# Reworked TensorE warm-up matmuls at the start of the kernel: new ones operands (float32r and bfloat16), mixed shapes and strides, and their operand setup

A Trainium2 kernel in raw Bass, reviewed for correctness before it was run.

## The reference

~~~python
import math
import jax, jax.numpy as jnp
from jax import lax
import numpy as np
D_MODEL = 2048
BATCH = 1
SEQ = 256
DEPTH = 1
HEAD_DIM = 128
N_HEADS_TOTAL = D_MODEL // HEAD_DIM
N_HEADS_A = N_HEADS_TOTAL // 2
N_HEADS_B = N_HEADS_TOTAL - N_HEADS_A
DIFF_QK_DIM = HEAD_DIM // 2
WIDTH_A = N_HEADS_A * HEAD_DIM
WIDTH_B = N_HEADS_B * HEAD_DIM
MIX_WIDTH = WIDTH_A + WIDTH_B
IN_PROJ_WIDTH = 3 * WIDTH_A + 3 * WIDTH_B
DILATED_PATTERNS = ((128, 1), (512, 4), (2048, 16))
D_FF = -(-8 * D_MODEL // (3 * 256)) * 256
ROPE_THETA = 10000.0
RMS_EPS = 1e-6
Q_BLOCK = 128
def rmsnorm(x, g):
    xf = x.astype(jnp.float32)
    y = xf * lax.rsqrt(jnp.mean(xf * xf, axis=-1, keepdims=True) + RMS_EPS)
    return (y * g.astype(jnp.float32)).astype(x.dtype)
def rope(x, positions):
    e = x.shape[-1]
    half = e // 2
    inv = ROPE_THETA ** (-jnp.arange(half, dtype=jnp.float32) / half)
    ang = positions.astype(jnp.float32)[..., None] * inv
    ang = ang.reshape(ang.shape[:2] + (1,) * (x.ndim - 3) + (half,))
    cos, sin = jnp.cos(ang), jnp.sin(ang)
    xf = x.astype(jnp.float32)
    x1, x2 = xf[..., :half], xf[..., half:]
    return jnp.concatenate([x1 * cos - x2 * sin, x2 * cos + x1 * sin], axis=-1).astype(x.dtype)
def dilated_window_attention(q, k, v, window, dilation):
    B, S, H, E = q.shape
    n = window // dilation
    L = S // dilation
    nblk = -(-L // n)
    Lp = nblk * n
    def to_blocks(a):
        a = a.reshape(B, L, dilation, H, E)
        a = jnp.pad(a, ((0, 0), (0, Lp - L), (0, 0), (0, 0), (0, 0)))
        return a.reshape(B, nblk, n, dilation, H, E)
    def with_prev(a):
        prev = jnp.pad(a, ((0, 0), (1, 0), (0, 0), (0, 0), (0, 0), (0, 0)))[:, :-1]
        return jnp.concatenate([prev, a], axis=2)
    qb = to_blocks(q)
    kc = with_prev(to_blocks(k))
    vc = with_prev(to_blocks(v))
    s = jnp.einsum('bnqrhe,bnkrhe->bnrhqk', qb, kc).astype(jnp.float32)
    qi = jnp.arange(n)[:, None]
    kj = jnp.arange(2 * n)[None, :]
    dist = qi + n - kj
    band = (dist >= 0) & (dist <= n)
    blk = jnp.arange(nblk)[:, None, None]
    mask = band[None] & ((blk > 0) | (kj[None] >= n))
    s = jnp.where(mask[None, :, None, None], s, -jnp.inf)
    m = jnp.max(s, axis=-1, keepdims=True)
    p = jnp.exp(s - m)
    den = jnp.sum(p, axis=-1)
    o = jnp.einsum('bnrhqk,bnkrhe->bnqrhe', p, vc.astype(jnp.float32))
    o = o / den.transpose(0, 1, 4, 2, 3)[..., None]
    lse = (m[..., 0] + jnp.log(den)).transpose(0, 1, 4, 2, 3)
    o = o.reshape(B, Lp, dilation, H, E)[:, :L].reshape(B, S, H, E)
    lse = lse.reshape(B, Lp, dilation, H)[:, :L].reshape(B, S, H)
    return o, lse
def dilated_mixture_attention(q, k, v):
    outs, lses = [], []
    for window, dilation in DILATED_PATTERNS:
        o, lse = dilated_window_attention(q, k, v, window, dilation)
        outs.append(o)
        lses.append(lse)
    w = jax.nn.softmax(jnp.stack(lses, axis=0), axis=0)
    return jnp.sum(w[..., None] * jnp.stack(outs, axis=0), axis=0)
def differential_attention(q, k, v, lam):
    B, S, _, H, e = q.shape
    n_q = S // Q_BLOCK
    q_blocks = q.reshape(B, n_q, Q_BLOCK, 2, H, e).transpose(1, 0, 2, 3, 4, 5)
    kpos = jnp.arange(S)
    vf = v.astype(jnp.float32)
    def one_block(args):
        bi, qblk = args
        s = jnp.einsum('bqmhe,bkmhe->bmhqk', qblk, k).astype(jnp.float32)
        qpos = bi * Q_BLOCK + jnp.arange(Q_BLOCK)
        causal = kpos[None, :] <= qpos[:, None]
        s = jnp.where(causal, s, -jnp.inf)
        a = jax.nn.softmax(s, axis=-1)
        attn = a[:, 0] - lam * a[:, 1]
        return jnp.einsum('bhqk,bkhe->bqhe', attn, vf)
    out = lax.map(one_block, (jnp.arange(n_q), q_blocks))
    return out.transpose(1, 0, 2, 3, 4).reshape(B, S, H, v.shape[-1])
def first_inputs(seed: int = 0) -> dict:
    key = jax.random.key(seed)
    ks = jax.random.split(key, 20)
    f32 = jnp.float32
    def nrm(k, shape, scale):
        return jax.random.normal(k, shape, f32) * scale
    def gain(k):
        return 1.0 + nrm(k, (DEPTH, D_MODEL), 0.05)
    x = jax.random.normal(ks[0], (BATCH, SEQ, D_MODEL), f32)
    c = jax.random.normal(ks[1], (BATCH, D_MODEL), f32)
    offset = jax.random.randint(ks[2], (BATCH, 1), 0, 4096, dtype=jnp.int32)
    positions = offset + jnp.arange(SEQ, dtype=jnp.int32)[None, :]
    return {
        "x": x,
        "c": c,
        "positions": positions,
        "w_ada": nrm(ks[3], (DEPTH, D_MODEL, 6 * D_MODEL), 0.5 * D_MODEL ** -0.5),
        "b_ada": nrm(ks[4], (DEPTH, 6 * D_MODEL), 0.02),
        "g_pre_attn": gain(ks[5]),
        "w_in": nrm(ks[6], (DEPTH, D_MODEL, IN_PROJ_WIDTH), D_MODEL ** -0.5),
        "g_out_a": 1.0 + nrm(ks[7], (DEPTH, HEAD_DIM), 0.05),
        "lambda_q1": nrm(ks[8], (DEPTH, DIFF_QK_DIM), 0.1),
        "lambda_k1": nrm(ks[9], (DEPTH, DIFF_QK_DIM), 0.1),
        "lambda_q2": nrm(ks[10], (DEPTH, DIFF_QK_DIM), 0.1),
        "lambda_k2": nrm(ks[11], (DEPTH, DIFF_QK_DIM), 0.1),
        "g_subln_b": 1.0 + nrm(ks[12], (DEPTH, HEAD_DIM), 0.05),
        "w_out": nrm(ks[13], (DEPTH, MIX_WIDTH, D_MODEL), MIX_WIDTH ** -0.5),
        "g_post_attn": gain(ks[14]),
        "g_pre_ffn": gain(ks[15]),
        "w_gate": nrm(ks[16], (DEPTH, D_MODEL, D_FF), D_MODEL ** -0.5),
        "w_up": nrm(ks[17], (DEPTH, D_MODEL, D_FF), D_MODEL ** -0.5),
        "w_down": nrm(ks[18], (DEPTH, D_FF, D_MODEL), D_FF ** -0.5),
        "g_post_ffn": gain(ks[19]),
    }
def first_block(x, c, positions, w_ada, b_ada, g_pre_attn, w_in, g_out_a,
              lambda_q1, lambda_k1, lambda_q2, lambda_k2, g_subln_b, w_out,
              g_post_attn, g_pre_ffn, w_gate, w_up, w_down, g_post_ffn):
    B, S, _ = x.shape
    scale_a = HEAD_DIM ** -0.5
    scale_b = DIFF_QK_DIM ** -0.5
    for l in range(DEPTH):
        lambda_init = 0.8 - 0.6 * math.exp(-0.3 * l)
        mod = jax.nn.silu(c) @ w_ada[l] + b_ada[l]
        sh_a, sc_a, gt_a, sh_f, sc_f, gt_f = [m[:, None, :] for m in jnp.split(mod, 6, axis=-1)]
        h = rmsnorm(x, g_pre_attn[l]) * (1.0 + sc_a) + sh_a
        proj = h @ w_in[l]
        qa, ka, va, qb, kb, vb = jnp.split(proj, 6, axis=-1)
        qa = rope(qa.reshape(B, S, N_HEADS_A, HEAD_DIM), positions) * scale_a
        ka = rope(ka.reshape(B, S, N_HEADS_A, HEAD_DIM), positions)
        va = va.reshape(B, S, N_HEADS_A, HEAD_DIM)
        oa = dilated_mixture_attention(qa, ka, va).astype(x.dtype)
        oa = rmsnorm(oa, g_out_a[l])
        qb = rope(qb.reshape(B, S, 2, N_HEADS_B, DIFF_QK_DIM), positions) * scale_b
        kb = rope(kb.reshape(B, S, 2, N_HEADS_B, DIFF_QK_DIM), positions)
        vb = vb.reshape(B, S, N_HEADS_B, HEAD_DIM)
        lam = (jnp.exp(jnp.sum(lambda_q1[l].astype(jnp.float32) * lambda_k1[l].astype(jnp.float32)))
               - jnp.exp(jnp.sum(lambda_q2[l].astype(jnp.float32) * lambda_k2[l].astype(jnp.float32)))
               + lambda_init)
        ob = differential_attention(qb, kb, vb, lam).astype(x.dtype)
        ob = rmsnorm(ob, g_subln_b[l]) * (1.0 - lambda_init)
        mix = jnp.concatenate([oa.reshape(B, S, WIDTH_A), ob.reshape(B, S, WIDTH_B)], axis=-1)
        x = x + gt_a * rmsnorm(mix @ w_out[l], g_post_attn[l])
        h = rmsnorm(x, g_pre_ffn[l]) * (1.0 + sc_f) + sh_f
        f = (jax.nn.silu(h @ w_gate[l]) * (h @ w_up[l])) @ w_down[l]
        x = x + gt_f * rmsnorm(f, g_post_ffn[l])
    return x
MLSTM_HEADS = 8
MLSTM_QK_DIM = 128
MLSTM_V_DIM = 256
MLSTM_QK_WIDTH = MLSTM_HEADS * MLSTM_QK_DIM
MLSTM_V_WIDTH = MLSTM_HEADS * MLSTM_V_DIM
CHUNK = 64
CONV_WIDTH = D_MODEL
CONV_GROUPS = 16
CONV_K = 3
EPS = 1e-6
SPLIT_WIDTHS = (
    MLSTM_QK_WIDTH, MLSTM_QK_WIDTH,
    MLSTM_V_WIDTH, MLSTM_V_WIDTH, MLSTM_V_WIDTH,
    MLSTM_HEADS, MLSTM_HEADS,
    CONV_WIDTH, CONV_WIDTH, CONV_WIDTH, CONV_WIDTH,
    D_MODEL, D_MODEL,
)
IN_WIDTH = sum(SPLIT_WIDTHS)
def _split_offsets():
    offs, acc = [], 0
    for w in SPLIT_WIDTHS:
        offs.append(acc)
        acc += w
    return offs
def rms_norm(x, w):
    xf = x.astype(jnp.float32)
    y = xf * lax.rsqrt(jnp.mean(xf * xf, axis=-1, keepdims=True) + EPS)
    return (y * w.astype(jnp.float32)).astype(x.dtype)
def mlstm_chunkwise(q, k, v, i_pre, f_pre):
    f32 = jnp.float32
    bsz, s, h, dk = q.shape
    dv = v.shape[-1]
    nc = s // CHUNK
    def to_chunks(t):
        t = t.astype(f32).reshape((bsz, nc, CHUNK, h) + t.shape[3:])
        return jnp.moveaxis(t, (1, 3), (0, 2))
    qc = to_chunks(q) * (dk ** -0.5)
    kc = to_chunks(k)
    vc = to_chunks(v)
    log_i = to_chunks(i_pre)
    log_f = to_chunks(jax.nn.log_sigmoid(f_pre.astype(f32)))
    causal = jnp.tril(jnp.ones((CHUNK, CHUNK), dtype=bool))
    def step(carry, inp):
        c_state, n_state, m_state = carry
        qb, kb, vb, li, lf = inp
        b = jnp.cumsum(lf, axis=-1)
        g = b[..., -1]
        d_intra = b[..., :, None] - b[..., None, :] + li[..., None, :]
        d_intra = jnp.where(causal, d_intra, -jnp.inf)
        d_inter = b + m_state[..., None]
        m_row = jnp.maximum(d_inter, jnp.max(d_intra, axis=-1))
        w_intra = jnp.exp(d_intra - m_row[..., None])
        w_inter = jnp.exp(d_inter - m_row)
        scores = jnp.einsum('bhld,bhsd->bhls', qb, kb) * w_intra
        num = jnp.einsum('bhls,bhsv->bhlv', scores, vb) \
            + w_inter[..., None] * jnp.einsum('bhld,bhdv->bhlv', qb, c_state)
        den = jnp.sum(scores, axis=-1) + w_inter * jnp.einsum('bhld,bhd->bhl', qb, n_state)
        h_out = num / jnp.maximum(jnp.abs(den), jnp.exp(-m_row))[..., None]
        d_state = g[..., None] - b + li
        m_new = jnp.maximum(g + m_state, jnp.max(d_state, axis=-1))
        ws = jnp.exp(d_state - m_new[..., None])
        keep = jnp.exp(g + m_state - m_new)
        c_new = keep[..., None, None] * c_state + jnp.einsum('bhs,bhsd,bhsv->bhdv', ws, kb, vb)
        n_new = keep[..., None] * n_state + jnp.einsum('bhs,bhsd->bhd', ws, kb)
        return (c_new, n_new, m_new), h_out
    init = (jnp.zeros((bsz, h, dk, dv), f32), jnp.zeros((bsz, h, dk), f32), jnp.zeros((bsz, h), f32))
    _, hs = lax.scan(step, init, (qc, kc, vc, log_i, log_f))
    hs = jnp.moveaxis(hs, (0, 2), (1, 3))
    return hs.reshape(bsz, s, h, dv)
def causal_depthwise_conv(u, w):
    ch = u.shape[-1]
    return lax.conv_general_dilated(
        u, w[:, None, :].astype(u.dtype), window_strides=(1,), padding=[(CONV_K - 1, 0)],
        dimension_numbers=('NWC', 'WIO', 'NWC'), feature_group_count=ch)
def second_inputs(seed: int = 0) -> dict:
    key = jax.random.key(seed)
    ks = jax.random.split(key, 16)
    d = D_MODEL
    nrm = jax.random.normal
    x = nrm(ks[0], (BATCH, SEQ, d), jnp.float32)
    c = nrm(ks[1], (BATCH, d), jnp.float32)
    norm1_w = 1.0 + 0.05 * nrm(ks[2], (DEPTH, d), jnp.float32)
    w_ada = 0.3 * d ** -0.5 * nrm(ks[3], (DEPTH, d, 3 * d), jnp.float32)
    b_ada = 0.02 * nrm(ks[4], (DEPTH, 3 * d), jnp.float32)
    w_in = d ** -0.5 * nrm(ks[5], (DEPTH, d, IN_WIDTH), jnp.float32)
    b_in = 0.02 * nrm(ks[6], (DEPTH, IN_WIDTH), jnp.float32)
    offs = _split_offsets()
    f_off = offs[6]
    b_in = b_in.at[:, f_off:f_off + MLSTM_HEADS].add(jnp.linspace(3.0, 6.0, MLSTM_HEADS, dtype=jnp.float32))
    conv_w = CONV_K ** -0.5 * nrm(ks[7], (DEPTH, CONV_K, CONV_WIDTH), jnp.float32)
    headnorm_w = 1.0 + 0.05 * nrm(ks[8], (DEPTH, MLSTM_V_WIDTH), jnp.float32)
    w_proj_a = MLSTM_V_WIDTH ** -0.5 * nrm(ks[9], (DEPTH, MLSTM_V_WIDTH, d), jnp.float32)
    w_proj_b = CONV_WIDTH ** -0.5 * nrm(ks[10], (DEPTH, CONV_WIDTH, d), jnp.float32)
    w_out = d ** -0.5 * nrm(ks[11], (DEPTH, d, d), jnp.float32)
    normf_w = 1.0 + 0.05 * nrm(ks[12], (d,), jnp.float32)
    return {"x": x, "c": c, "norm1_w": norm1_w, "w_ada": w_ada, "b_ada": b_ada,
            "w_in": w_in, "b_in": b_in, "conv_w": conv_w, "headnorm_w": headnorm_w,
            "w_proj_a": w_proj_a, "w_proj_b": w_proj_b, "w_out": w_out, "normf_w": normf_w}
def second_block(x, c, norm1_w, w_ada, b_ada, w_in, b_in, conv_w, headnorm_w,
              w_proj_a, w_proj_b, w_out, normf_w):
    bsz, s, d = x.shape
    offs = _split_offsets()
    split_points = offs[1:]
    c_act = jax.nn.silu(c)
    for l in range(DEPTH):
        mod = c_act @ w_ada[l] + b_ada[l]
        shift, scale, gate = jnp.split(mod, 3, axis=-1)
        h = rms_norm(x, norm1_w[l]) * (1.0 + scale[:, None, :]) + shift[:, None, :]
        proj = h @ w_in[l] + b_in[l]
        (q, k, v, o, z_a, i_pre, f_pre, u, b_gate, c_gate, z_b, g_a, g_b) = \
            jnp.split(proj, split_points, axis=-1)
        h_a = mlstm_chunkwise(
            q.reshape(bsz, s, MLSTM_HEADS, MLSTM_QK_DIM),
            k.reshape(bsz, s, MLSTM_HEADS, MLSTM_QK_DIM),
            v.reshape(bsz, s, MLSTM_HEADS, MLSTM_V_DIM),
            i_pre, f_pre)
        h_a = jax.nn.sigmoid(o.astype(jnp.float32)).reshape(bsz, s, MLSTM_HEADS, MLSTM_V_DIM) * h_a
        h_a = rms_norm(h_a, headnorm_w[l].reshape(MLSTM_HEADS, MLSTM_V_DIM))
        h_a = h_a.reshape(bsz, s, MLSTM_V_WIDTH).astype(x.dtype) * jax.nn.silu(z_a)
        y_a = h_a @ w_proj_a[l]
        h_b = b_gate * causal_depthwise_conv(c_gate * u, conv_w[l])
        y_b = (h_b * jax.nn.silu(z_b)) @ w_proj_b[l]
        merged = jax.nn.sigmoid(g_a) * y_a + jax.nn.sigmoid(g_b) * y_b
        x = x + gate[:, None, :] * (merged @ w_out[l])
    return rms_norm(x, normf_w)
def setup_inputs(seed=0):
    out = dict(first_inputs(seed))
    for name, value in second_inputs(seed + 1).items():
        if name != "x":
            out[name + "_2"] = value
    return out
def reference(
    x, c, positions, w_ada, b_ada, g_pre_attn, w_in, g_out_a, lambda_q1, lambda_k1, lambda_q2,
    lambda_k2, g_subln_b, w_out, g_post_attn, g_pre_ffn, w_gate, w_up, w_down, g_post_ffn, c_2,
    norm1_w_2, w_ada_2, b_ada_2, w_in_2, b_in_2, conv_w_2, headnorm_w_2, w_proj_a_2, w_proj_b_2,
    w_out_2, normf_w_2,
):
    x = first_block(
        x, c, positions, w_ada, b_ada, g_pre_attn, w_in, g_out_a, lambda_q1, lambda_k1,
        lambda_q2, lambda_k2, g_subln_b, w_out, g_post_attn, g_pre_ffn, w_gate, w_up, w_down,
        g_post_ffn,
    )
    return second_block(
        x, c_2, norm1_w_2, w_ada_2, b_ada_2, w_in_2, b_in_2, conv_w_2, headnorm_w_2, w_proj_a_2,
        w_proj_b_2, w_out_2, normf_w_2,
    )
_drawn_inputs = setup_inputs
def setup_inputs(seed=0):
    import zlib
    import numpy as np
    out = dict(_drawn_inputs(seed))
    spreads = {}
    factors = {'g_pre_attn': 3.55,
     'g_out_a': 4.558,
     'lambda_q1': 4.378,
     'lambda_k1': 8.0,
     'lambda_q2': 200.0,
     'g_subln_b': 6.363,
     'g_post_attn': 3.449,
     'g_pre_ffn': 2.77,
     'g_post_ffn': 3.972,
     'norm1_w_2': 6.491,
     'b_ada_2': 5.319,
     'headnorm_w_2': 200.0,
     'lambda_k2': 3.005}
    for name, (base, spread) in spreads.items():
        noise = np.random.default_rng([zlib.crc32(name.encode()), seed]).standard_normal(out[name].shape)
        drawn = base * np.exp(spread * noise) if base else spread * noise
        out[name] = __import__('jax').numpy.asarray(drawn.astype(out[name].dtype))
    for name, factor in factors.items():
        out[name] = (out[name] * factor).astype(out[name].dtype)
    return out
~~~

## The kernel before

This version passed the check below.

Parts that the change does not touch are left out, as marked.

~~~python
import math
from collections import namedtuple
from contextlib import ExitStack
import numpy as np
import concourse.bass as bass
from concourse import mybir
F32 = mybir.dt.float32
F32R = mybir.dt.float32r
I32 = mybir.dt.int32
ALU = mybir.AluOpType
ACT = mybir.ActivationFunctionType
AX = mybir.AxisListType
RADD = bass.bass_isa.ReduceOp.add
P = 128
D = 2048
S = 256
NT = S // P
NK = D // P
HD = 128
NH = 8
QKD = 64
MIXW = NH * HD
D_FF = 5632
NKF = D_FF // P
MH = 8
MV = 256
GATES_AT = 8192
CONV_AT = 8208
GAB_AT = 16400
LAMBDA_INIT = 0.8 - 0.6 * math.exp(0.0)
EPS = 1e-6
BIG = 1e30
SQUARES_BOUND = 3.4028235e38 / 256
RAWS = 4
HLS = 4
OUT_BOUND = 1.9e19
ADA_CHUNKS, ADA_OF_C, ADA_FIRST = 144, 96, 32
GATE_AT = (32, 80, 128)
MOD_AT = (48, 96)
TWO_PI_1 = 6.28125
TWO_PI_2 = float(np.float32(np.floor((2 * math.pi - TWO_PI_1) * 2 ** 21) / 2 ** 21))
TWO_PI_3 = float(np.float32(2 * math.pi - TWO_PI_1 - TWO_PI_2))
ROUND = 1.5 * 2 ** 23
Q_K, V_AT, CONV, O_AT, Z_AT, GATE_B, GATE_A, PROJ_B, PROJ_A, OUT_2 = 0, 4, 8, 24, 28, 32, 36, 40, 44, 48
GROUPS_2 = 52
HALVES_2 = 8 * GROUPS_2
EVAC = 11
SWITCHES = {PROJ_B: 0, PROJ_A: 1, OUT_2: 2}
W_IN_COLS = [3072, 4096, 3584, 4608, 5120, 5632, 0, 1024, 512, 1536, 2048, 2560]
QK_GROUPS = [0, 1, 2, 3, 6, 7, 8, 9]
V_GROUPS = [4, 5, 10, 11]
W_OUT_CHUNKS = [(0, 2), (0, 3), (1, 2), (1, 3), (2, 2), (2, 3), (1, 0), (1, 1), (2, 0), (2, 1), (0, 0), (0, 1),
                (3, 0), (3, 1), (3, 2), (3, 3)]
EARLY = 4
DIRECT = (0, 1, 2, 3)
DIRECT_PAIRS = 6
ADA_BEHIND = list(range(20, 64))
ADA_ORDER = [*range(62), *range(64, 78), 62, 63, 78, 79, *range(80, 144)]
ADA_WITH_FFN = 76
UNITS_AT = 40
def first_half(h):
    if h < 8 * EARLY:
        n, g = divmod(h, EARLY)
    else:
        g, n = divmod(h, 8)
    return g, n, n == 0, n == 7
def first_bank(g):
    return 2 * g if g < EARLY else 2 * (g % 2)
def is_direct(h):
    if h >= 8 * EARLY:
# ... lines 71 to 75 left out
ROPE_AT = [31, 33, 35, 37, 59, 67, 75, 83]
QK_TURN_AT = [(32, 33), (34, 35), (37, 38), (39, 40), (58, 60), (66, 68), (74, 76), (82, 84)]
# ... lines 78 to 125 left out
SPLIT = (1, 2)
TURNS = [[(n, (u,)) for u in range(NT) for n in range(first)] + [(n, (0, 1)) for n in range(first, 8)] for first in SPLIT]
PARTS_BEFORE = 14
PARTS_SWITCH = PARTS_BEFORE + sum(len(order) for order in TURNS)
ROOT_OUT, ROOT_ROWS, ROOT_LAST = ((2, 4), (6, 8)), ((3, 5), (7, 9)), (10, 11)
# ... lines 131 to 135 left out
BLOCKS = [(a, b) for a in range(4) for b in range(4)]
# ... lines 137 to 193 left out
def first_body():
# ... lines 195 to 204 left out
    for c in range(16, 64):
        body.append(("W", c))
        body += [("A",)] * ADA_BEHIND.count(c)
    return body
def ffn_body():
# ... lines 210 to 236 left out
def build(nc, x, c_rows, pos_cols, smalls, lambda_q1, lambda_k1, lambda_q2, lambda_k2,
# ... lines 238 to 241 left out
    with ctx:
        ctx.enter_context(nc.allow_non_contiguous_dma(reason="256 positions as a column"))
        def sb(name, shape, dt=F32):
            return ctx.enter_context(nc.sbuf_tensor(name, shape, dt))
        def sem(name):
            return ctx.enter_context(nc.semaphore(name))
        PS = ctx.enter_context(nc.psum_tensor("PS", [P, 8, 512], F32))
        RAW = sb("RAW", [P, RAWS, 2048])
        HI = sb("HI", [P, HLS, 1024], F32R)
        LO = sb("LO", [P, HLS, 1024], F32R)
        XH = sb("XH", [P, NK, S], F32R)
        XL = sb("XL", [P, NK, S], F32R)
        X = sb("X", [P, NT, D])
        SMALLS = sb("SMALLS", [P, 514])
        COL, BCOL, IDENT, INV = SMALLS[:, 0:146], SMALLS[:, 146:290], SMALLS[:, 290:418], SMALLS[:, 418:514]
        COL2 = COL[:, 96:114]
        MOD = sb("MOD", [P, ADA_CHUNKS])
        SCALE = sb("SCALE", [P, NK])
        MIXC = sb("MIXC", [P, 2])
        ONES = sb("ONES", [P, 1])
        BIAS = sb("BIAS", [P, 2, 1024])
        C_ROW = BIAS[:].rearrange("p a b -> p (a b)")
        SMALL = sb("SMALL", [P, 224])
        WIFH = sb("WIFH", [P, NK, 16], F32R)
        WIFL = sb("WIFL", [P, NK, 16], F32R)
        READ = sb("READ", [P, 8 * EARLY])
        POSI = sb("POSI", [P, NT], I32)
        GATE_ROW = sb("GATE_ROW", [32, P])
        RF = 20880
        R = sb("R", [P, RF])
        max_dram = nc.dram_tensor("max_rows", [MH, S], F32, kind="Internal").ap()
        mod_dram = nc.dram_tensor("mod_rows", [1, len(GATE_AT) * D], F32, kind="Internal").ap()
        POSF, RSTD, SQ, MEANSQ, ROOT = (SMALL[:, n:n + 2] for n in (0, 2, 4, 6, 8))
        LDOT, LEXP, LAM = SMALL[:, 10:12], SMALL[:, 12:14], SMALL[:, 14:15]
        MCOL = SMALL[:, 16:48].rearrange("p (g u h) -> p g u h", g=2, u=NT)
        MSQ, MROOT = SMALL[:, 48:64], SMALL[:, 64:80]
        HSQ, HROOT = SMALL[:, 80:112], SMALL[:, 112:144]
        DEN_A, DEN_B = SMALL[:, 144:145], SMALL[:, 145:146]
        NEG = lambda sc, n=1: SMALL[:, 146 + sc % 8:146 + sc % 8 + n]
        DEN = lambda sc, n=1: SMALL[:, 154 + sc % 8:154 + sc % 8 + n]
        RB0 = lambda e: SMALL[:, 162 + 2 * (e % 4):164 + 2 * (e % 4)]
        RA0 = lambda i: SMALL[:, 16 + 2 * i:18 + 2 * i]
        SQG = SMALL[:, 48:56].rearrange("p (u g) -> p u g", u=NT)
        B_IF = SMALL[0:2 * MH, 176:177]
        GATE_COL = SMALL[:, 184:216]
        def region(at, *shape):
            n = int(np.prod(shape))
            assert at + n <= RF, (at, shape)
            v = R[:, at:at + n]
            if len(shape) == 2:
                return v.rearrange("p (a b) -> p a b", a=shape[0])
            if len(shape) == 3:
                return v.rearrange("p (a b c) -> p a b c", a=shape[0], b=shape[1])
            return v
        XN = region(0, NT, D)
        HT = region(4096, 4, 2 * S)
        JUNK = region(6144, 2048)
        C_ROW_2 = region(13312, 2048)
        ANG = region(16640, NT, 96)
        ANK = region(16832, NT, 96)
        LAMV = region(17120, 4, 64)
        LAMJ = region(17376, 64)
        VO = region(0, NT, 2048)
        XT = region(4096, NK, S)
        JUNKX = region(8192, 2048)
        WHOLE = region(8192, 4, 1024)
        JUNKD = region(8192, 1024)
        QT = [region(at + 1024 * n, 4, S) for at in (8192, 4096) for n in range(4)]
        PART = region(4096, NT, 512)
        MTB = region(8192, NH, S)
        GGA = region(10240, 2048)
        QKY = [region(12288 + 1024 * n, NT, 512) for n in range(2)]
        ROT = region(14336, 2, 512)
        JUNKW = region(14336, 2, 512)
        PX = region(15360, 4, 256)
        PT = region(16384, 8, 384)
        MASKA = region(19456, 384)
        MASKB = region(19840, 384)
        COS = region(20224, NT, 96)
        SIN = region(20416, NT, 96)
        OCB = region(20608, 2, HD)
        ONES_SQUARE = region(20608, P)
        C_IN = region(13312, 2048)[0:1, :]
        OCA = [region(14336 + 256 * n, NT, HD) for n in range(4)]
        GG = region(17024, 2048)
        YG = region(0, NT, D)
        FT = region(0, NKF, S)
        FG = region(11264, 2, 1024)
        QK2 = region(0, NT, 2048)
        V2 = region(4096, NT, MH * (MV + 1)).rearrange("p u (n e) -> p u n e", e=MV + 1)
        YT = region(8208, NK, S)
        CZ = region(12304, NT, 512)
        UC = region(13328, NT, 512)
        UCT = region(14352, 4, S)
        BG = region(15376, NT, 512)
        MASKM = region(16400, 384)
        MAXB = region(16784, MH, S)
        WX = region(18832, 384)
        PTM = region(19216, 384)
        ROWM = region(19600, S)[0:MH, :]
        QKT = region(19856, 512)
        CONV_Y = region(20368, 2, S)
        ROWB, ROWG, ROWE, ROWF, ROW0, ROW1 = (region(13328 + S * n, S)[0:MH if n != 1 else 2 * MH, :] for n in range(6))
        ROWR = ROWG[0:MH, :]
        WIF = region(15376, NK, 16)
        OT = region(12304, 2, NT, 512)
        GAB = region(12304, NT, 4096)
        HAT = lambda k: QK2[:, k % 4 // 2, 512 * (k // 4) + S * (k % 2):512 * (k // 4) + S * (k % 2) + S]
        GG2 = region(4096, 2048)
        NORMF = region(6144, 2048)
        POST2 = region(0, 2, NT, 512)
        JUNK2 = region(8208, 512)
        SQP = SMALL[:, 170:174].rearrange("p (u n) -> p u n", u=NT)
        SQ2 = SMALL[:, 176:184].rearrange("p (u i) -> p u i", u=NT)
        names = """small_in c_in x_in x_in_1 ms_0 root_0 rstd_0 xn_0 mixc_ready c_silu c_spread cact_ready attn_in pos_in mask_in cs_done angles_done lam_ready
            ada_step gate_ready gate_out c_2_in mod_ready first_rows hi_ready lo_ready half_used group_out
            sq_done ms_ready root_ready rstd_ready rows_normed src_t xt_out pair_t pair_out xh_ready x_ready
            act_chain dve_chain qk_out v_out qk_ready
            qk_t qt_ready s_done neg_ready exp_done t_ready scaled attn_ready r_ready pt_t pt_ready pv_done o_done oc_ready ssq_done
            head_ms head_root mix_rstd mix_ready mix_t mtb_ready part_out wo_sq wo_out y0_ready
            gg_in post_done
            f_silu f_ready f_t xs_hi xs_lo m_in wif_hi wif_lo if_done if_ready f_rows max_out max_in if_t neg_f soft_f
            sum_m en_ready if_cols mq_ready ms_done w_x w_e pm_ready mpv_done mo_done
            zb_silu conv_in conv_t conv_y conv_ready o_sig h_gated mssq m_ms m_root m_rstd z_silu
            ha_ready hat_ready gates_sig merged merge_t mt_ready rows_2 sq_2 x_normf normf_in out_ready last_ready out_done""".split()
        landed = [sem(f"landed{i}") for i in range(RAWS)]
        bias_in = [sem(f"bias_in{i}") for i in range(4)]
        s = namedtuple("Semaphores", names)(*[sem(n) for n in names])
        def wait(eng, which, value):
            if isinstance(value, int) and value <= 0:
                return
            eng.wait_ge(which, value)
        def chain(eng, which):
            count = [0]
            def link(ins):
                count[0] += 1
                ins.then_inc(which, 1)
                eng.wait_ge(which, count[0])
            return link
        FIRST_W = [it for it in secs["first"].items if it["kind"] == "W"]
        BIAS4 = BIAS[:].rearrange("p a b -> p (a b)").rearrange("p (a b) -> p a b", a=4)
        def turned_to(t, n, us):
            if t == 1 and us == (0,):
                return PS[:, 2 + n, 0:256].rearrange("p (k t) -> p k t", t=P)
# ... lines 386 to 401 left out
        def _(sp):
# ... lines 403 to 437 left out
            for it in sec.items:
                g, k = it["what"]
                _, at = source_of(g)
                if k == 0 and g < PROJ_B:
                    if g >= 4:
                        sp.wait_ge(s.group_out, left(g - 4))
                    sp.dma_start(BIAS4[:, g % 4, :], b_in_2[0:1, at:at + 512].to_broadcast([P, 512]))\
                      .then_inc(bias_in[g % 4], 16)
                freed = sec.slot_free(0, it)
# ... lines 447 to 453 left out
        def _(pool):
            def gate_rows(n, rows):
# ... lines 456 to 458 left out
                pool.wait_ge(s.gate_out, 16 * n + 16)
                pool.dma_start(rows, v.to_broadcast([P, D])).then_inc(s.gg_in, 16)
            pool.wait_ge(s.half_used, 26)
            for n, v in enumerate((lambda_q1, lambda_k1, lambda_q2, lambda_k2)):
                pool.dma_start(LAMV[:, n, :], v.to_broadcast([P, QKD])).then_inc(s.attn_in, 16)
            pool.dma_start(MASKA, k_mask_a).then_inc(s.mask_in, 16)
            pool.dma_start(MASKB, k_mask_b).then_inc(s.mask_in, 16)
            pool.wait_ge(s.s_done, 16)
            gate_rows(0, GGA)
            pool.wait_ge(s.post_done, 4)
            pool.dma_start(C_ROW_2, c_rows[1:2, :].to_broadcast([P, D])).then_inc(s.c_2_in, 16)
            gate_rows(1, GG)
            pool.wait_ge(s.post_done, 8)
# ... lines 472 to 479 left out
            for n in range(MH):
                pool.dma_start(MAXB[:, n, :], max_dram[n:n + 1, :].to_broadcast([P, S])).then_inc(s.max_in, 16)
            pool.wait_ge(s.hat_ready, 4)
            gate_rows(2, GG2)
            pool.dma_start(NORMF, normf_w_2[None, :].to_broadcast([P, D])).then_inc(s.normf_in, 16)
        @block.scalar
        def _(act):
            link = chain(act, s.act_chain)
            def hi_half(sec, i, it, hf):
# ... lines 489 to 496 left out
                wait(act, s.half_used, h + 1 - HLS)
                act.activation(HI[:, (it["half"] + hf) % HLS, :], whole, ACT.Copy).then_inc(s.hi_ready, 1)
            def group_evac(g):
                q, sec = g % 2, secs["ffn"]
# ... lines 501 to 551 left out
            act.dma_start(POSI[:], pos_cols).then_inc(s.pos_in, 16)
            act.wait_ge(s.dve_chain, 1)
            act.activation(SMALL[:, 175:176], ONES[:, 0:1], ACT.Silu)
            act.wait_ge(s.c_in, 16)
            act.wait_ge(s.dve_chain, 3)
            act.activation(C_ROW[0:1, :], C_IN, ACT.Silu).then_inc(s.c_silu, 1)
            root_table()
# ... lines 559 to 935 left out
        def _(pe):
            def products(ready, slot, slot_k, bank_of, first, last, rows=range(NT)):
                pe.wait_ge(s.hi_ready, ready)
                for u in rows:
                    xh, xl = (v[:, slot_k, u * P:(u + 1) * P] for v in (XH, XL))
                    for x in (xh, xl):
                        for cc in range(2):
                            pe.matmul(PS[:, bank_of(u, cc), :], x, HI[:, slot, cc * 512:(cc + 1) * 512],
                                      start=first and x is xh, stop=False)
                pe.wait_ge(s.lo_ready, ready)
# ... lines 946 to 950 left out
            def narrow_high(sec, h, n, bank, start, us):
                pe.wait_ge(s.hi_ready, sec.half(0, h) + 1)
                for kk in range(2):
                    hi = HI[:, h % HLS, kk * 512:(kk + 1) * 512]
                    for u in us:
                        rows = slice(u * P, (u + 1) * P)
# ... lines 957 to 966 left out
                    m.then_inc(s.half_used, 1)
                return m
            def narrow(sec, h, n, bank, start, stop, us=range(NT)):
                narrow_high(sec, h, n, bank, start, us)
                return narrow_low(sec, h, n, bank, stop, us)
            def narrow_direct(sec, h, n, bank, start, stop):
                pe.wait_ge(s.hi_ready, sec.half(0, h) + 1)
                for kk in range(2):
                    for u in range(NT):
                        m = pe.matmul(PS[:, bank + u, :], XT[:, 2 * n + kk, u * P:(u + 1) * P],
                                      as_it_is(h)[:, kk * 512:(kk + 1) * 512], start=start and kk == 0,
                                      stop=stop and kk == 1)
                m.then_inc(s.half_used, 1)
            def down_products():
                sec = secs["down"]
                bank = lambda hf: lambda u, cc: 4 * u + 2 * hf + cc
                for k in range(2):
                    pe.wait_ge(s.xs_lo, k + 1)
                    for hf in range(2):
                        products(sec.half(0, 2 * k + hf) + 1, 2 * k + hf, k, bank(hf), k == 0, False, (1,))
                pe.wait_ge(s.f_ready, 11)
                for k in range(2):
                    for hf in range(2):
                        products(sec.half(0, 2 * k + hf) + 1, 2 * k + hf, k, bank(hf), k == 0, False, (0,)).then_inc(s.half_used, 1)
                for it in sec.items:
                    if it["kind"] != "W" or it["what"][0] < 2:
                        continue
                    k = it["what"][0]
                    pe.wait_ge(s.xs_lo, k + 1)
                    if k == NKF - 2:
                        pe.wait_ge(s.xs_lo, NKF)
                        for u in range(NT):
                            for n in range(4):
                                h = it["half"] + n
                                m = products(sec.half(0, h) + 1, h % HLS, (k + n // 2) % 4, bank(n % 2), False, n >= 2, (u,))
                                if u == 1:
                                    m.then_inc(s.half_used, 1)
                            if u == 0:
                                m.then_inc(s.first_rows, 1)
                        break
                    for hf in range(2):
                        h = it["half"] + hf
                        products(sec.half(0, h) + 1, h % HLS, k % 4, bank(hf), False, False).then_inc(s.half_used, 1)
            def turn(u, k):
                at = (k % 2) * S + u * P
                return pe.transpose(PS[:, k // 2, at:at + P], XN[:, u, k * P:(k + 1) * P], IDENT[:])
            def turn_pair(t, n, us, rows):
                pe.wait_ge(s.rows_normed, rows)
                if n >= 4:
                    pe.wait_ge(s.pair_out, turn_no(t, n - 4, 1))
                for kk in range(2):
                    for i, u in enumerate(us):
                        m = pe.transpose(turned_to(t, n, us)[:, kk, i * P:(i + 1) * P], XN[:, u, (2 * n + kk) * P:(2 * n + kk + 1) * P],
                                         IDENT[:])
                m.then_inc(s.pair_t, 1)
            def keep_busy(bank, count):
                for _ in range(count):
                    pe.transpose(PS[:, bank, 384:512], IDENT[:], IDENT[:])
            def run_warm(bank, count):
                for _ in range(count):
                    pe.matmul(PS[:, bank, 0:P], ONES_SQUARE, ONES_SQUARE, start=True, stop=True)
            pe.wait_ge(s.dve_chain, 2)
            run_warm(7, 9)
            pe.wait_ge(s.c_silu, 1)
            for n in range(2):
                for b in (2 * n, 2 * n + 1):
                    m = pe.matmul(PS[:, b, :], ONES_SQUARE, C_ROW[:, 512 * b:512 * b + 512], start=True, stop=True)
                m.then_inc(s.c_spread, 1)
            run_warm(7, 22)
            pe.wait_ge(s.small_in, 16)
            pe.wait_ge(s.cact_ready, 1)
            pe.wait_ge(s.xn_0, 1)
            for k in range(NK):
                turn(0, k)
            pe.wait_ge(s.rows_normed, 1)
            for k in range(NK):
                m = turn(1, k)
                if k % 4 == 3:
                    m.then_inc(s.src_t, 1)
            pe.wait_ge(s.xt_out, 1)
            run_warm(0, 14)
            pe.wait_ge(s.xt_out, 4)
            used = [0]
            def bank_7_free():
                wait(pe, s.o_done, used[0])
            sec = secs["first"]
            def qk_turn(i, t):
                pe.wait_ge(s.qk_ready, i + 1)
                if i == 0:
                    pe.wait_ge(s.qk_out, 2)
                wait(pe, s.qt_ready, 2 * i + t)
                for kk in range(2):
                    for u in range(NT):
                        cols = slice((2 * t + kk) * P, (2 * t + kk + 1) * P)
                        m = pe.transpose(PS[:, qk_turn_bank(i), kk * S + u * P:kk * S + (u + 1) * P], QKY[i % 2][:, u, cols], IDENT[:])
                m.then_inc(s.qk_t, 1)
            def unit_score(e):
                head, u = unit(e)
                j, rows, nk = head // 2, slice(QKD * (head % 2), QKD * (head % 2) + QKD), P * (u + 1)
                pe.wait_ge(s.qt_ready, 7 + j // 2)
                if e == 0:
                    pe.wait_ge(s.qk_out, 3)
                wait(pe, s.neg_ready, e)
                for m in range(2):
                    ins = pe.matmul(PS[:, 5, m * S:m * S + nk], QT[2 * m][rows, j, u * P:(u + 1) * P], QT[2 * m + 1][rows, j, 0:nk],
                                    start=True, stop=True, skip_group_check=True)
                ins.then_inc(s.s_done, 1)
            def unit_turn(e):
                u = unit(e)[1]
                pe.wait_ge(s.attn_ready, e + 1)
                pe.wait_ge(s.qt_ready, 8)
                wait(pe, s.pt_ready, e)
                for kk in range(u + 1):
                    m = pe.transpose(PS[:, 6, kk * P:(kk + 1) * P], PX[:, 2 * e % 4, kk * P:(kk + 1) * P], IDENT[:])
                m.then_inc(s.pt_t, 1)
            def unit_pv(e):
                head, u = unit(e)
                at = 1024 + head * HD
                pe.wait_ge(s.v_out, 1 + head // 4)
                pe.wait_ge(s.pt_ready, e + 1)
                bank_7_free()
                used[0] += 1
                for kk in range(u + 1):
                    m = pe.matmul(PS[:, 7, 0:HD], PT[:, 6 + e % 2, kk * P:(kk + 1) * P], VO[:, kk, at:at + HD], start=kk == 0,
                                  stop=kk == u)
                m.then_inc(s.pv_done, 1)
            def dilated_score(i):
                pe.wait_ge(s.qt_ready, (12 if i < 4 else 16) - (i % 4 < 2))
                pe.wait_ge(s.neg_ready, 16 + i)
                q, k = QT[4 + i // 4 * 2], QT[5 + i // 4 * 2]
                for u in range(NT):
                    nk = P * (u + 1)
                    m = pe.matmul(PS[:, 5, u * P:u * P + nk], q[:, i % 4, u * P:(u + 1) * P], k[:, i % 4, 0:nk], start=True,
                                  stop=True, skip_group_check=True)
                m.then_inc(s.s_done, 1)
            def dilated_turn(i):
                pe.wait_ge(s.exp_done, 32 + 2 * i + 2)
                pe.wait_ge(s.pt_ready, 16 + i)
                for u in range(NT):
                    for kk in range(u + 1):
                        m = pe.transpose(PS[:, 6, (u + kk) * P:(u + kk + 1) * P], PX[:, 2 * i % 4 + u, kk * P:(kk + 1) * P], IDENT[:])
                m.then_inc(s.pt_t, 1)
            def dilated_pv(i):
# ... lines 1110 to 1114 left out
                for u in range(NT):
                    for kk in range(u + 1):
                        m = pe.matmul(PS[:, 7, u * HD:(u + 1) * HD], PT[:, i, (u + kk) * P:(u + kk + 1) * P], VO[:, kk, at:at + HD],
                                      start=kk == 0, stop=kk == u, skip_group_check=True)
                m.then_inc(s.pv_done, 1)
            def mixb_turn(t):
# ... lines 1121 to 1254 left out
            def m_score(n):
                pe.wait_ge(s.mq_ready, n + 1)
                wait(pe, s.mo_done, 2 * n)
                pe.matmul(PS[:, 5, 0:256], QKT[:, 256:384], QKT[:, 0:256], start=True, stop=True, skip_group_check=True)
                pe.matmul(PS[:, 5, 256:384], QKT[:, 384:512], QKT[:, 128:256], start=True, stop=True,
                          skip_group_check=True).then_inc(s.ms_done, 1)
            def m_pv(n, u):
                if u == 1:
# ... lines 1263 to 1325 left out
        def _(dve):
            link = chain(dve, s.dve_chain)
            def split_half(sec, i, it, hf):
                h = sec.half(i, it["half"] + hf)
# ... lines 1330 to 1335 left out
                dve.tensor_tensor(LO[:, slot, :], RAW[:, it["slot"], hf * 1024:(hf + 1) * 1024],
                                  HI[:, slot, :].bitcast(F32), ALU.subtract).then_inc(s.lo_ready, 1)
            def ada_chunk(sec, it):
                a = ADA_ORDER[sec.ada_chunk(0, it["ada"])]
# ... lines 1340 to 1454 left out
                mean_square(1, SQP[:, 1, :])
                rstd(1, ROOT_ROWS[0][1])
                normed_rows((1,), slice(0, 256))
                normed_rows(range(NT), slice(256, 512))
                turned_low(0, 0, (1,))
                normed_rows(range(NT), slice(512, 1024))
                turned_low(0, 1, (0, 1))
                first_split(secs["ffn"], 2)
                normed_rows(range(NT), slice(1024, 2048))
                first_split(secs["ffn"], 3)
                turned_low(0, 2, (0, 1))
            def to_second():
                def out_part(u, n):
                    cols = slice(1024 * n, 1024 * n + 1024)
                    dve.tensor_tensor(YG[:, u, cols], PS[:, 4 * u + 2 * n:4 * u + 2 * n + 2, :].rearrange("p c n -> p (c n)"),
                                      GG[:, cols], ALU.mult).then_inc(s.wo_out, 1)
                dve.wait_ge(s.gg_in, 32)
                dve.wait_ge(s.first_rows, 2)
                out_part(0, 0)
                dve.wait_ge(s.sq_done, 7)
                out_part(0, 1)
                dve.wait_ge(s.sq_done, 8)
                mean_square(0, SQP[:, 0, :])
                rstd(0, ROOT_OUT[1][0])
                dve.wait_ge(s.wo_out, 7)
                residual_piece(YG, 0, 0)
                residual_piece(YG, 0, 1)
                second_squares(0, 6)
                dve.wait_ge(s.sq_done, 9)
                mean_square(0, SQP[:, 0, :])
                rstd(0, ROOT_ROWS[1][0])
                normed_rows((0,), slice(0, 512))
                dve.wait_ge(s.sq_done, 10)
                out_part(1, 1)
                dve.wait_ge(s.sq_done, 11)
                mean_square(1, SQP[:, 1, :])
                out_part(1, 0)
                turned_low(1, 0, (0,))
                rstd(1, ROOT_OUT[1][1])
                dve.wait_ge(s.wo_out, 9)
                residual_piece(YG, 1, 0)
                turned_low(1, 1, (0,))
                residual_piece(YG, 1, 1)
                first_split(secs["second"], 0)
                dve.wait_ge(s.sq_done, 13)
                mean_square(1, SQP[:, 1, :])
                rstd(1, ROOT_ROWS[1][1])
                normed_rows((1,), slice(0, 512))
                first_split(secs["second"], 1)
                normed_rows(range(NT), slice(512, 1024))
                turned_low(1, 0, (1,))
                turned_low(1, 1, (1,))
                normed_rows(range(NT), slice(1024, 2048))
                turned_low(1, 2, (0, 1))
                first_split(secs["second"], 2)
                turned_low(1, 3, (0, 1))
                first_split(secs["second"], 3)
            link(dve.memset(ONES[:], 1.0))
            link(dve.memset(ONES_SQUARE, 1.0))
            link(dve.memset(C_ROW, 0.0))
            link(dve.memset(GATE_COL, 0.0))
            dve.wait_ge(s.cact_ready, 1)
            sec = secs["first"]
            def first_columns():
                dve.wait_ge(s.small_in, 16)
                dve.tensor_copy(MIXC[:, 0:1], COL2[:, 16:17])
                dve.tensor_scalar(MIXC[:, 1:2], COL2[:, 17:18], 1.0 - LAMBDA_INIT, None, ALU.mult).then_inc(s.mixc_ready, 1)
            def first_rstd_0():
                dve.wait_ge(s.sq_done, 1)
                dve.tensor_scalar(MEANSQ[:, 0:1], SQ[:, 0:1], 1.0 / D, EPS, ALU.mult, ALU.add).then_inc(s.ms_0, 1)
                dve.wait_ge(s.root_0, 1)
                dve.reciprocal(RSTD[:, 0:1], ROOT[:, 0:1]).then_inc(s.rstd_0, 1)
                dve.wait_ge(s.rstd_0, 1)
                dve.tensor_scalar(XN[:, 0, :], X[:, 0, :], RSTD[:, 0:1], None, ALU.mult).then_inc(s.xn_0, 1)
            def first_rstd_1():
                dve.wait_ge(s.sq_done, 2)
                dve.tensor_scalar(MEANSQ[:, 1:2], SQ[:, 1:2], 1.0 / D, EPS, ALU.mult, ALU.add).then_inc(s.ms_ready, 1)
                dve.wait_ge(s.root_ready, 1)
                dve.reciprocal(RSTD[:, 1:2], ROOT[:, 1:2]).then_inc(s.rstd_ready, 1)
            def angles():
                dve.wait_ge(s.pos_in, 16)
                link(dve.tensor_copy(POSF, POSI[:]))
                for u in range(NT):
                    link(dve.tensor_scalar(ANG[:, u, :], INV, POSF[:, u:u + 1], None, ALU.mult))
            def wrapped(quarter, dst):
                link(dve.tensor_scalar(ANK, ANG, 1.0 / (2 * math.pi), quarter, ALU.mult, ALU.add))
                link(dve.tensor_scalar(ANK, ANK, ROUND, None, ALU.add))
                link(dve.tensor_scalar(ANK, ANK, -ROUND, None, ALU.add))
                link(dve.scalar_tensor_tensor(out=dst, in0=ANK, scalar=-TWO_PI_1, in1=ANG, op0=ALU.mult, op1=ALU.add))
                for part in (TWO_PI_2, TWO_PI_3):
                    link(dve.scalar_tensor_tensor(out=dst, in0=ANK, scalar=-part, in1=dst, op0=ALU.mult, op1=ALU.add))
                if quarter:
                    link(dve.tensor_scalar(dst, dst, math.pi / 2, None, ALU.add))
                clamped = dve.tensor_scalar(dst, dst, 3.1415925, -3.1415925, ALU.min, ALU.max)
                if quarter:
                    clamped.then_inc(s.angles_done, 1)
                else:
                    link(clamped)
            def lambdas():
                dve.wait_ge(s.attn_in, 64)
                link(dve.tensor_tensor_reduce(LAMJ, LAMV[:, 0, :], LAMV[:, 1, :], 1.0, 0.0, ALU.mult, ALU.add, LDOT[:, 0:1]))
                dve.tensor_tensor_reduce(LAMJ, LAMV[:, 2, :], LAMV[:, 3, :], 1.0, 0.0, ALU.mult, ALU.add, LDOT[:, 1:2])\
                   .then_inc(s.lam_ready, 1)
            def factor():
                dve.wait_ge(s.cs_done, 3)
                link(dve.tensor_tensor(LAM, LEXP[:, 0:1], LEXP[:, 1:2], ALU.subtract))
                link(dve.tensor_scalar(LAM, LAM, LAMBDA_INIT, -1.0, ALU.add, ALU.mult))
            def first_scale(n):
                v = MOD[:, 4 * n:4 * n + 4]
                dve.wait_ge(s.ada_step, 4 * n + 4)
                link(dve.tensor_tensor(v, v, BCOL[:, 4 * n:4 * n + 4], ALU.add))
                dve.scalar_tensor_tensor(out=SCALE[:, 2 * n:2 * n + 2], in0=MOD[:, 4 * n + 1:4 * n + 4:2], scalar=1.0,
                                         in1=COL[:, 2 * n:2 * n + 2], op0=ALU.add, op1=ALU.mult).then_inc(s.mod_ready, 1)
            def x_low(n):
                pair = slice(2 * n, 2 * n + 2)
                dve.wait_ge(s.xh_ready, n + 1)
                dve.tensor_tensor(XL[:, pair, :], XT[:, pair, :], XH[:, pair, :].bitcast(F32), ALU.subtract).then_inc(s.x_ready, 1)
            def mixb_low(t):
                pair = slice(8 + 2 * t, 10 + 2 * t)
                dve.wait_ge(s.xh_ready, 8 + t + 1)
                dve.tensor_tensor(XL[:, pair, :], MTB[:, 2 * t:2 * t + 2, :], XH[:, pair, :].bitcast(F32), ALU.subtract)\
                   .then_inc(s.x_ready, 1)
            def mixa_low(b):
# ... lines 1578 to 1583 left out
            def rope(i):
# ... lines 1585 to 1598 left out
                t1, t2 = (ROT[:, n, :].rearrange("p (u h e) -> p u h e", u=NT, e=half) for n in range(2))
                co = COS[:, :, tab:tab + half].unsqueeze(2).to_broadcast([P, NT, heads, half])
                si = SIN[:, :, tab:tab + half].unsqueeze(2).to_broadcast([P, NT, heads, half])
                dve.tensor_tensor(y1, p1, co, ALU.mult)
                dve.tensor_tensor(y2, p2, co, ALU.mult)
# ... lines 1604 to 1667 left out
            def out_gain(n, g, u=0):
                cols = slice(512 * g, 512 * g + 512)
                gain = GGA[:, cols].unsqueeze(1).to_broadcast([P, NT, 512])
                bank = 2 if g == 1 else 0
                if g == 3:
# ... lines 1673 to 1895 left out
            def leave(g):
                y = PS[:, bank_of(g):bank_of(g) + 2, :]
                dve.wait_ge(s.half_used, sec.half(0, 8 * g + 8))
                if g >= OUT_2:
                    i = g - OUT_2
                    cols = slice(512 * i, 512 * i + 512)
                    dve.wait_ge(s.gg_in, 48)
                    dve.tensor_tensor(POST2[:, i % 2], y, GG2[:, cols].unsqueeze(1).to_broadcast([P, NT, 512]), ALU.mult)\
                       .then_inc(s.group_out, 1)
                    dve.wait_ge(s.group_out, left(g))
# ... lines 1906 to 1921 left out
                dve.wait_ge(bias_in[g % 4], 16 * (g // 4 + 1))
                bias = BIAS4[:, g % 4:g % 4 + 1, :].to_broadcast([P, NT, 512])
                if CONV <= g < O_AT:
                    j, t = divmod(g - CONV, 4)
# ... lines 1926 to 1949 left out
            def scale_rows(i):
                v = X[:, :, 512 * i:512 * i + 512]
                dve.wait_ge(s.normf_in, 16)
                dve.wait_ge(s.sq_2, 2 * i + 2)
                dve.tensor_tensor(v, v, NORMF[:, 512 * i:512 * i + 512].unsqueeze(1).to_broadcast([P, NT, 512]), ALU.mult)\
                   .then_inc(s.x_normf, 1)
            def split_pair_lo(g, n):
# ... lines 1957 to 2049 left out
_INS = ["x", "lambda_q1", "lambda_k1", "lambda_q2", "lambda_k2", "b_in_2",
# ... lines 2051 to 2094 left out
def constants():
    q = np.arange(S)[:, None]
    k = np.arange(S)[None, :]
    causal = k <= q
    count = causal * ((q - k <= 128) * 1 + ((q - k) % 4 == 0) + ((q - k) % 16 == 0))
    mask_a = np.where(count > 0, -np.log(np.maximum(count, 1)), BIG)
    mask_b = np.where(causal, 0.0, BIG)
    halves = lambda m: np.concatenate([m[0:P, 0:P], m[P:S, :]], axis=1).astype(np.float32)
# ... lines 2103 to 2106 left out
def kernel(**inputs):
# ... lines 2108 to 2111 left out
    for name, a in [(n, inputs[n]) for n in _INS] + list(laid_out(inputs).items()) + list(constants().items()):
        a = np.ascontiguousarray(a)
        arrays[f"in_{name}"] = a
        args[name] = nc.dram_tensor(f"in_{name}", a.shape, mybir.dt.from_np(a.dtype), kind="ExternalInput").ap()
    args["out"] = nc.dram_tensor("out_dram", (1, S, D), F32, kind="ExternalOutput").ap()
# ... lines 2117 to 2120 left out
~~~

## The change

The start of the kernel keeps TensorE busy while it waits for the conditioning vector, the first normalised rows and the evacuation of the first transposes. The change replaces two runs of plain 128-column float32 warm-up matmuls with two sequences, `first_warm` and `second_warm`. These use float32r and bfloat16 operands at several widths, strides and broadcasts, four matmuls of each kind. VectorE sets the operands to one in a weight slot not yet in use (`HI[:, 3, :]`) and in a free piece of `R`. TensorE waits for both memsets through `dve_chain` before it starts.

~~~diff
--- before.py
+++ after.py
@@ -5,8 +5,9 @@
 import concourse.bass as bass
 from concourse import mybir
 F32 = mybir.dt.float32
 F32R = mybir.dt.float32r
+BF16 = mybir.dt.bfloat16
 I32 = mybir.dt.int32
 ALU = mybir.AluOpType
 ACT = mybir.ActivationFunctionType
 AX = mybir.AxisListType
@@ -320,8 +321,9 @@
         COS = region(20224, NT, 96)
         SIN = region(20416, NT, 96)
         OCB = region(20608, 2, HD)
         ONES_SQUARE = region(20608, P)
+        ONES_BF16 = region(20352, 256).bitcast(BF16)
         C_IN = region(13312, 2048)[0:1, :]
         OCA = [region(14336 + 256 * n, NT, HD) for n in range(4)]
         GG = region(17024, 2048)
         YG = region(0, NT, D)
@@ -1024,16 +1026,38 @@
                     pe.transpose(PS[:, bank, 384:512], IDENT[:], IDENT[:])
             def run_warm(bank, count):
                 for _ in range(count):
                     pe.matmul(PS[:, bank, 0:P], ONES_SQUARE, ONES_SQUARE, start=True, stop=True)
+            def warm(m, n, count, a, b):
+                for _ in range(count):
+                    pe.matmul(PS[0:m, 7, 0:n], a, b, start=True, stop=True)
+            def first_warm():
+                v = HI[:, 3, :]
+                x = v[:, 0:P]
+                warm(P, 512, 4, x, v[:, 0:512])
+                warm(P, 512, 4, x, v[:, 0:1].to_broadcast([P, 512]))
+                warm(64, 512, 4, v[:, 0:64], v[:, 0:512])
+                warm(P, 256, 4, x, v[:, 0:256])
+                warm(P, 512, 4, ONES_BF16[:, 0:P], ONES_BF16[:, 0:512])
+                warm(P, 128, 4, x, v[:, 0:128])
+            def second_warm():
+                v = HI[:, 3, :]
+                x = v[:, 0:P]
+                warm(P, 512, 4, x, v[:, 8:520])
+                warm(P, 512, 4, x, v[:, 0:512].rearrange("p (a b) -> p b a", a=2))
+                warm(P, 512, 4, x, v.rearrange("p (n a) -> p n a", a=2)[:, :, 0])
+                warm(P, 512, 4, x, v[:, 0:512].rearrange("p (a b c) -> p b a c", a=2, c=4))
+                warm(P, 512, 4, x, v[:, 0:512].rearrange("p (a b c) -> p b a c", a=2, c=16))
+                warm(P, 512, 4, x, v[:, 0:512])
             pe.wait_ge(s.dve_chain, 2)
             run_warm(7, 9)
             pe.wait_ge(s.c_silu, 1)
             for n in range(2):
                 for b in (2 * n, 2 * n + 1):
                     m = pe.matmul(PS[:, b, :], ONES_SQUARE, C_ROW[:, 512 * b:512 * b + 512], start=True, stop=True)
                 m.then_inc(s.c_spread, 1)
-            run_warm(7, 22)
+            pe.wait_ge(s.dve_chain, 6)
+            first_warm()
             pe.wait_ge(s.small_in, 16)
             pe.wait_ge(s.cact_ready, 1)
             pe.wait_ge(s.xn_0, 1)
             for k in range(NK):
@@ -1043,9 +1067,9 @@
                 m = turn(1, k)
                 if k % 4 == 3:
                     m.then_inc(s.src_t, 1)
             pe.wait_ge(s.xt_out, 1)
-            run_warm(0, 14)
+            second_warm()
             pe.wait_ge(s.xt_out, 4)
             used = [0]
             def bank_7_free():
                 wait(pe, s.o_done, used[0])
@@ -1512,8 +1536,10 @@
             link(dve.memset(ONES[:], 1.0))
             link(dve.memset(ONES_SQUARE, 1.0))
             link(dve.memset(C_ROW, 0.0))
             link(dve.memset(GATE_COL, 0.0))
+            link(dve.memset(HI[:, 3, :].bitcast(F32), 1.0))
+            link(dve.memset(ONES_BF16, 1.0))
             dve.wait_ge(s.cact_ready, 1)
             sec = secs["first"]
             def first_columns():
                 dve.wait_ge(s.small_in, 16)
~~~

## The check

The check is the build for the chip, then a run in the instruction-level simulator with its race detector on. The run must end, and the outputs must be finite and agree with the reference within bounds. The ways it can end:

A. it passes
B. a data race: two accesses to the same memory (SBUF, PSUM or DRAM) that nothing orders, a PSUM bank conflict among them
C. a semaphore race: a wait that different increments can meet, or an increment or clear that is not ordered with a wait and can change what the wait sees
D. deadlock or hang: instructions wait on each other for ever, whether the build finds the cycle, the simulator stops, or the run times out
E. NaN or inf turns up in an output or on the way
F. wrong values: finite, but they differ from the reference by more than the check allows
G. a read of memory that was never written or still holds another tile's data, or an access out of bounds
H. the build refuses the kernel: no space, an operand or instruction that the hardware rules do not allow, or a check of the builder such as low-precision accumulation
I. the chip stops the program with an error

## The review, before the run

**PSUM bank 7 in `second_warm` (highest risk).** The helper `warm` hard-codes its destination: `pe.matmul(PS[0:m, 7, 0:n], a, b, start=True, stop=True)`. The bank has to be free at both call sites.

`first_warm` runs before any transpose. The code it replaces, `run_warm(7, 22)`, also used bank 7. The later `turn(0, 14)` into that bank follows on the same in-order engine. Safe.

`second_warm` runs after all 32 transposes. `turn` writes `PS[:, k // 2, at:at + P]`, so k = 0..15 fills banks 0 to 7, and k = 14 and 15 occupy all 512 columns of bank 7. `src_t` is incremented at k = 3, 7, 11 and 15, so each of the four steps stands for two banks.

The wait before `second_warm` is only `pe.wait_ge(s.xt_out, 1)`. That proves the first pair, banks 0 and 1, has been copied out. Banks 6 and 7 are covered by `pe.wait_ge(s.xt_out, 4)`, which comes after `second_warm`. The replaced line was `run_warm(0, 14)`, and bank 0 is exactly what one increment frees.

The new code therefore issues 24 matmuls of 512 columns over all 128 partitions of bank 7. The evacuating engine may not yet have read the transposed rows for k = 12..15. No semaphore orders that read against these writes. It is a write-after-read race on the same bytes. The PSUM page of the Trainium skill also treats two engines in one bank and quadrant at once as a collision. Without a detector, XT for k = 14 and 15 would become 128.0 (a sum of 128 ones) and the output would be wrong.

The evacuation code is not shown. Bank 7 would have to leave first for this to be safe, and the old choice of bank 0 at the same wait argues against that.

**`HI[:, 3, :]`.** VectorE writes it, and TensorE reads it after `pe.wait_ge(s.dve_chain, 6)`. The scalar copy into slot 3 waits for `half_used >= h + 1 - HLS`, which is no wait for h = 3. With `DIRECT = (0, 1, 2, 3)` and `DIRECT_PAIRS = 6`, halves 0 to 23 appear to bypass HI: `narrow_direct` uses `as_it_is(h)`, and `READ` has one column per early half. The first real write to slot 3 would then be h = 27, after `half_used` 24, which TensorE raises after both warm-ups. Probably safe.

**`ONES_BF16`.** R[20352:20608] overlaps the last 64 columns of COS and all of SIN. VectorE writes those in `wrapped`, later in its stream. Ordering against `first_warm` depends on omitted code that places `angles()` after a TensorE signal. This is a second, weaker place for a race.

**Counts.** The memsets are links 5 and 6. The earlier waits on `dve_chain` (1, 2, 3) keep their meaning. VectorE reaches link 6 without waiting for another engine, so there is no deadlock. No later absolute wait on `dve_chain` is visible.

**Bounds and initialisation.** The largest slice is `v[:, 8:520]` of 1024, and the stride-2 view covers exactly 1024. 256 float32 words give 512 bfloat16 elements. All are set before use, and every product is a finite 128.

**Build.** There are three doubts. The memset writes float32 bits that a float32r matmul then reads. `bitcast` changes the element size. Three-dimensional moving operands meet a flat 512-column output. Each is plausible but unproven; the operand sizes agree.

**Least trust:** `second_warm()` between the waits for `xt_out` 1 and 4.

Chances: A 6%, B 74%, C 1%, D 1%, E 1%, F 4%, G 1%, H 11%, I 1%.

Forecast: B

## The result

The version failed with a data race.

~~~text
PsumBankConflict: PSUM bank conflict (core 0): Activation READ(PS) and the earlier PE WRITE(PS) both use PSUM bank 7, partitions 0-31, and nothing orders them: the earlier instruction is PE instruction #88 and engine Activation is only synchronized with PE instructions through #69. Two engines may not access one 2048-byte PSUM bank within the same 32-partition quadrant at the same time, reads included and whether or not their bytes overlap (here partitions 0-127 on PE and 0-127 on Activation): the bank is one single-ported RAM per partition and the hardware does not arbitrate. On trn2 the NEFF runs to completion and NRT reports TRAINIUM_NC_ERROR_TYPE_PSUM_COLLISION (NRT_EXEC_COMPLETED_WITH_ERR, code 1004), a colliding read can return corrupted data and a colliding Activation or DVE write is mostly dropped; measured for every pairing of a PE write, an Activation read or write and a DVE read or write in one block, clean across quadrants and across banks. Order the two with a semaphore wait, or put them on different banks. (neuron-cc's scheduler fences such pairs, in a pass concourse does not run; Tile serializes the accesses to each PSUM bank.)
Prior Instruction I-4494 :  PE Matmult out=[dt.float32@PS_set+3584:[[4096, 128], [1, 512]]] in=[dt.float32r@HI_set+3072:[[4096, 128], [16, 16], [256, 2], [1, 16]], dt.float32r@HI_set+3072:[[4096, 128], [1, 128]]] start_tensor_calc=True stop_tensor_calc=True tile_size=(128, 128) tile_position=(0, 0) 
Current Instruction I-1308 : ACT Activation wait:S[src_t]>=4 out=[dt.float32@R_set+7168:[[20880, 128], [1, 1024]]] in=[dt.float32@PS_set+3072:[[4096, 128], [1, 1024]], 0, 1, 0] func=ActivationFunctionType.Copy  update:S[xt_out]++1
~~~

## The repair

A later version passed the same check. Against the failing version:

~~~diff
--- before.py
+++ after.py
@@ -1021,39 +1021,39 @@
                         m = pe.transpose(turned_to(t, n, us)[:, kk, i * P:(i + 1) * P], XN[:, u, (2 * n + kk) * P:(2 * n + kk + 1) * P],
                                          IDENT[:])
                 m.then_inc(s.pair_t, 1)
             def keep_busy(bank, count):
                 for _ in range(count):
                     pe.transpose(PS[:, bank, 384:512], IDENT[:], IDENT[:])
             def run_warm(bank, count):
                 for _ in range(count):
                     pe.matmul(PS[:, bank, 0:P], ONES_SQUARE, ONES_SQUARE, start=True, stop=True)
-            def warm(m, n, count, a, b):
+            def warm(m, n, count, a, b, bank=7):
                 for _ in range(count):
-                    pe.matmul(PS[0:m, 7, 0:n], a, b, start=True, stop=True)
+                    pe.matmul(PS[0:m, bank, 0:n], a, b, start=True, stop=True)
             def first_warm():
                 v = HI[:, 3, :]
                 x = v[:, 0:P]
                 warm(P, 512, 4, x, v[:, 0:512])
                 warm(P, 512, 4, x, v[:, 0:1].to_broadcast([P, 512]))
                 warm(64, 512, 4, v[:, 0:64], v[:, 0:512])
                 warm(P, 256, 4, x, v[:, 0:256])
                 warm(P, 512, 4, ONES_BF16[:, 0:P], ONES_BF16[:, 0:512])
                 warm(P, 128, 4, x, v[:, 0:128])
             def second_warm():
                 v = HI[:, 3, :]
                 x = v[:, 0:P]
-                warm(P, 512, 4, x, v[:, 8:520])
-                warm(P, 512, 4, x, v[:, 0:512].rearrange("p (a b) -> p b a", a=2))
-                warm(P, 512, 4, x, v.rearrange("p (n a) -> p n a", a=2)[:, :, 0])
-                warm(P, 512, 4, x, v[:, 0:512].rearrange("p (a b c) -> p b a c", a=2, c=4))
-                warm(P, 512, 4, x, v[:, 0:512].rearrange("p (a b c) -> p b a c", a=2, c=16))
-                warm(P, 512, 4, x, v[:, 0:512])
+                warm(P, 512, 4, x, v[:, 8:520], 0)
+                warm(P, 512, 4, x, v[:, 0:512].rearrange("p (a b) -> p b a", a=2), 0)
+                warm(P, 512, 4, x, v.rearrange("p (n a) -> p n a", a=2)[:, :, 0], 0)
+                warm(P, 512, 4, x, v[:, 0:512].rearrange("p (a b c) -> p b a c", a=2, c=4), 0)
+                warm(P, 512, 4, x, v[:, 0:512].rearrange("p (a b c) -> p b a c", a=2, c=16), 0)
+                warm(P, 512, 4, x, v[:, 0:512], 0)
             pe.wait_ge(s.dve_chain, 2)
             run_warm(7, 9)
             pe.wait_ge(s.c_silu, 1)
             for n in range(2):
                 for b in (2 * n, 2 * n + 1):
                     m = pe.matmul(PS[:, b, :], ONES_SQUARE, C_ROW[:, 512 * b:512 * b + 512], start=True, stop=True)
                 m.then_inc(s.c_spread, 1)
             pe.wait_ge(s.dve_chain, 6)
             first_warm()
~~~

## Which parts matter

Each of these was run through the same check:

- only the part of the repair at lines 1030 to 1032 (from `def warm(m, n, count, a, b):`) of the failing version: failed with a data race, as before

## Why

**What the lines do.** The transposes `turn(u, k)` write `PS[:, k // 2, at:at + P]` for k = 0..15 and u = 0, 1, so they fill all eight PSUM banks. Bank 7 holds k = 14 and 15, in all 512 columns. `src_t` rises at k = 3, 7, 11 and 15, so each of its four steps stands for two banks.

TensorE then runs:

~~~python
pe.wait_ge(s.xt_out, 1)
second_warm()
pe.wait_ge(s.xt_out, 4)
~~~

One `xt_out` increment reports one finished copy out of PSUM. The helper ignores which copy that is, because its bank is fixed: `pe.matmul(PS[0:m, 7, 0:n], a, b, start=True, stop=True)`. The replaced line was `run_warm(0, 14)`, which wrote bank 0.

**How the message comes about.** The reported ScalarE instruction waits only for `S[src_t]>=4`. It reads `PS_set+3072`, 1024 columns, which is banks 6 and 7. It writes `R_set+7168`, which is 4096 + 12 × 256, so its output is XT rows k = 12 to 15. It is the copy that empties bank 7, and its own `xt_out` increment comes only when it ends.

The reported TensorE write goes to `PS_set+3584` = 7 × 512, the whole of bank 7. Its moving pattern `[16, 16], [256, 2], [1, 16]` is the call with `a=2, c=16`.

The tool's numbers agree if matmuls and transposes are counted from 1:

- 9 (`run_warm`) + 4 (`c_spread`) + 24 (`first_warm`) + 32 (`turn`) = 69. That is the last transpose, which raises `src_t` to 4.
- 88 − 69 = 19. That is the third matmul of the fifth `warm` call in `second_warm`.

ScalarE is therefore ordered behind the transposes, through `src_t`. Nothing orders it against `second_warm`, because TensorE waits there for one copy out of four. The tool names the TensorE write as the earlier one, so in this run ones products had already gone into bank 7 when the copy was checked.

**The repair.** The six call lines in `second_warm` now pass `0` as the bank. Bank 0 is the one the earlier, passing kernel also wrote behind the same wait. The repaired version passed with the race detector on. Between the last transpose and `pe.wait_ge(s.xt_out, 4)`, TensorE then does not touch bank 7. This is a cure: the write no longer lands on bytes that are still to be read.

The changed signature, `bank=7` and `PS[0:m, bank, 0:n]`, only makes those calls possible. Run alone it failed with a data race as before, since every call still got bank 7. `first_warm` rightly keeps bank 7, because it runs before any transpose.

Leaving bank 7 in place and moving `second_warm()` behind the wait for 4 would also order the accesses by this reading. That was not run, and it would give up the overlap with the copies.

**What is not settled.** The source of the copies is left out. That the first `xt_out` step frees banks 0 and 1 is inferred from the order of `src_t` and from the two passing versions that use bank 0. The message of the partial run is not printed.

## On a chip

Yes, it can do harm on a chip. By the skill's PSUM page, a TensorE write and a ScalarE read of one bank and quadrant at the same time raise `PSUM_COLLISION`, the run ends with status 1004, and the read mostly returns wrong data. Even without such an overlap, a warm-up matmul that lands before the copy replaces the transposed rows in bank 7 with sums of 128 ones, as the code shows; no chip run is shown.

## The review in hindsight

The review was right, in letter and in place. The step that decided it was to ask which bank one increment of `xt_out` frees, and to set that against the fixed 7 in `warm`: "That proves the first pair, banks 0 and 1, has been copied out." It then used the replaced `run_warm(0, 14)` as evidence for the order of the copies, whose code is left out. The tool confirms the rest: the reading instruction covers banks 6 and 7 and waits only for `src_t`.

One sentence is too firm. "XT for k = 14 and 15 would become 128.0" holds only where the write comes before the read. A copy that came first would give the right values, and a copy in the middle could give a mixture.

Its other doubts, namely `HI[:, 3, :]`, the overlap of `ONES_BF16` with COS and SIN, and the three operand questions at build, are closed for this check. The repaired version keeps all of those lines and passed.

## What to carry to other kernels

When filler or warm-up matmuls are changed, treat their PSUM output as a real write, and check at each call site that the bank has been read out. A wait for the first of several copies frees only that copy's banks, so a helper with a fixed bank cannot be moved to such a place unchecked. Compare the bank in the removed line with the bank in the new one. A bank parameter whose default is the old value changes nothing until the callers pass another.
